# Modulated block: two-direction chunked recurrent attention, gating unit, routed experts

A Trainium2 kernel in Tile, and a series of changes to it. Each change is traced through the code, then its result is given.

The kernel normalises and modulates a latent and a context sequence, projects them with weights streamed by `WStream` and split into high and low `F32R` parts, and prepares keys, values and decays per column tile `ct` for two directions. Results of this preparation that do not stay on chip are queued in `spills` and written to DRAM by `flush()` on `SY`, which also issues the weight loads. A chunked recurrence, gated branches, an output projection and a top-64 expert routing stage follow. Most SBUF tiles come from the pool `big` under three tags: `w` (3 slots), mainly for raw weights, `s` (11) and `k4` (35), while PSUM tiles share eight banks. Semaphores and slot grants are generated, so a first write that finds no free slot waits until an earlier tile of its tag has had its last reader.

## The inputs

The reference program's inputs, by name, type and shape:

~~~text
x: float32 [1, 512, 1024]
c: float32 [1, 1024]
ctx: float32 [1, 256, 1024]
c_ctx: float32 [1024]
ada_w: float32 [1, 1024, 6144]
ada_b: float32 [1, 6144]
w_in: float32 [1, 1024, 7552]
shift_conv: float32 [1, 3, 3456]
w0: float32 [1, 2, 1024]
w2: float32 [1, 2, 64, 1024]
a0: float32 [1, 2, 1024]
a2: float32 [1, 2, 64, 1024]
g2: float32 [1, 128, 1024]
k_k: float32 [1, 1024]
k_a: float32 [1, 1024]
r_k: float32 [1, 16, 64]
lnx_g: float32 [1, 1024]
lnx_b: float32 [1, 1024]
sgu_ln_g: float32 [1, 1024]
sgu_ln_b: float32 [1, 1024]
sgu_w: float32 [1, 8, 128, 128]
sgu_b: float32 [1, 8, 128]
w_branch_a: float32 [1, 1024, 1024]
w_branch_b: float32 [1, 1024, 1024]
w_out: float32 [1, 1024, 1024]
ln1_g: float32 [1, 1024]
ln1_b: float32 [1, 1024]
router_w: float32 [1, 1024, 16]
exp_w1: float32 [1, 16, 1024, 2048]
exp_w3: float32 [1, 16, 1024, 2048]
exp_w2: float32 [1, 16, 2048, 1024]
ln2_g: float32 [1, 1024]
ln2_b: float32 [1, 1024]
~~~

## The kernel

This version passes the check below. Parts that the changes do not touch are left out, as marked.

~~~python
from contextlib import ExitStack
import concourse.bass as bass
import concourse.tile as tile
from concourse import mybir
from concourse._compat import with_exitstack
F32 = mybir.dt.float32
F32R = mybir.dt.float32r
I32 = mybir.dt.int32
AF = mybir.ActivationFunctionType
OP = mybir.AluOpType
AX = mybir.AxisListType
PSUM = bass.MemoryType.PSUM
DRAM = bass.MemoryType.DRAM
D = 1024
KT = 8
TL = 512
TC = 256
TT = TL + TC
C = 64
NCX = TC // C
NCL = TL // C
NC = NCX + NCL
NE = 16
FF = 2048
ALPHA = 2.0 ** 0.25
LN_EPS = 1e-5
GN_EPS = 64e-5
DEC = float(__import__("math").exp(-0.5))
BUFS = {"w": 3, "s": 11, "k4": 35}
PC = {}
_n = 0
for _k, _w in (("w0", 16), ("a0", 16), ("k_k", 8), ("k_a", 8), ("lnx_g", 8), ("lnx_b", 8), ("r_k", 8),
               ("shift", 81), ("ada_b", 16)):
    PC[_k] = _n
    _n += _w
NPC = _n
ROWS = ["sgu_ln_g", "sgu_ln_b", "sgu_b", "ln1_g", "ln1_b", "ln2_g", "ln2_b"]
@with_exitstack
def block_kernel(es: ExitStack, tc, x, ctx, cT, ada_w, ada_b, pc, rows, w_ch, w_vs, w2, a2, g2, sgu_w,
                 wba, wbb, w_out, rw, e1, e3, e2, out):
    nc = tc.nc
    V, S, G, PE, SY = nc.vector, nc.scalar, nc.gpsimd, nc.tensor, nc.sync
    cp = es.enter_context(tc.tile_pool(name="const", bufs=1))
    sm = es.enter_context(tc.tile_pool(name="small", bufs=2))
    big = es.enter_context(tc.tile_pool(name="big", bufs=1))
    pp = es.enter_context(tc.tile_pool(name="ps", bufs=8, space=PSUM))
    dp = es.enter_context(tc.tile_pool(name="dr", bufs=1, space=DRAM))
    es.enter_context(tc.manual_schedule())
    cnt = [0]
    def nm(p):
        cnt[0] += 1
        return f"{p}{cnt[0]}"
    def T(shape, name="t", dt=F32, tag="k4"):
        return big.tile(shape, dt, name=nm(name), tag=tag, bufs=BUFS[tag])
    def P(name="p"):
        return pp.tile([128, 512], F32, name=nm(name), tag="ps")
    def mm(o, l, r, start=True, stop=True):
        PE.matmul(o, l, r, start=start, stop=stop, skip_group_check=True)
    def mm3(o, l, r, start, stop):
        mm(o, l[0], r[0], start, False)
        mm(o, l[0], r[1], False, False)
        mm(o, l[1], r[0], False, stop)
    cTt = cp.tile([128, KT, 2], F32, name="cTt")
    SY.dma_start(cTt, cT)
    pcol = cp.tile([128, NPC], F32, name="pcol")
    SY.dma_start(pcol, pc)
    def col(name, i):
        j = PC[name] + i
        return pcol[:, j:j + 1]
    jp = T([128, 128], "jp", I32)
    G.iota(jp, pattern=[[1, 128]], base=0, channel_multiplier=-1)
    ident = cp.tile([128, 128], F32, name="ident")
    V.tensor_scalar(ident, jp, 0.0, None, op0=OP.is_equal)
    bones = cp.tile([128, 128], F32, name="bones")
    V.memset(bones, 0.0)
    V.memset(bones[0:64, 0:64], 1.0)
    V.memset(bones[64:128, 64:128], 1.0)
    jd = T([128, 64], "jd", I32)
    js = T([128, 64], "js", I32)
# ... lines 80 to 82 left out
    mS = cp.tile([128, 64], F32, name="mS")
    mF = cp.tile([128, 64], F32, name="mF")
    mR = cp.tile([128, 64], F32, name="mR")
    V.tensor_scalar(mS, jd, 0.0, None, op0=OP.is_gt)
    V.tensor_scalar(mF, jd, 0.0, None, op0=OP.is_ge)
    V.tensor_scalar(mR, js, 63.0, None, op0=OP.is_lt)
    rmask = T([128, TT], "rmask")
    G.memset(rmask, 1.0)
    G.memset(rmask[:, ::C], 0.0)
    iotas = cp.tile([128, 64], F32, name="iotas")
    G.iota(iotas, pattern=[[1, 64]], base=0, channel_multiplier=0, allow_small_or_imprecise_dtypes=True)
    omka = cp.tile([128, KT], F32, name="omka")
    V.tensor_scalar(omka, pcol[:, PC["k_a"]:PC["k_a"] + 8], -1.0, 1.0, op0=OP.mult, op1=OP.add)
    gC = cp.tile([128, 2, NC, KT], F32, name="gC")
    def rstd(v, n, eps):
        a = sm.tile([128, n], F32, name=nm("rv"), tag=f"rv{n}")
        y = sm.tile([128, n], F32, name=nm("ry"), tag=f"ry{n}")
        t = sm.tile([128, n], F32, name=nm("rt"), tag=f"rt{n}")
        V.tensor_scalar(a, v, eps, None, op0=OP.add)
        S.activation(t, a, AF.Sqrt)
        V.reciprocal(y, t)
        V.tensor_mul(t, y, y)
        V.tensor_mul(t, t, a)
        V.tensor_scalar(t, t, -0.5, 1.5, op0=OP.mult, op1=OP.add)
        V.tensor_mul(y, y, t)
        return y
    def ln_stats(xt, mv):
        st = sm.tile([128, 2, 6], F32, name=nm("st"), tag="st")
        for h in range(2):
            V.bn_stats(st[:, h, :], xt[:, h * 512:h * 512 + 512])
        V.bn_aggr(mv, st)
    def split(t, shape, eng=None):
        h = T(shape, "H", F32R)
        l = T(shape, "L", F32R)
        S.activation(h, t, AF.Copy)
        (eng or G).tensor_tensor(l, t, h.bitcast(F32), OP.subtract)
        return h, l
    class WStream:
        def __init__(self, srcs, ahead=3, pre=1, eng=None, plain=None):
            self.srcs, self.ahead, self.pre, self.eng = srcs, ahead, pre, eng
            self.raw, self.hl, self.plain = {}, {}, plain or {}
            self.nl = self.ns = 0
        def load_to(self, n):
            while self.nl < min(n, len(self.srcs)):
                t = T([128, 1024], "w", tag="w")
                SY.dma_start(t, self.srcs[self.nl])
                self.raw[self.nl] = t
                self.nl += 1
        def step(self):
            n = self.ns
            self.load_to(n + 1 + self.ahead)
            t = self.raw.pop(n)
            if n in self.plain:
                self.plain[n](t)
            else:
                self.hl[n] = split(t, [128, 1024], self.eng)
            self.ns += 1
        def get(self, n):
            while self.ns <= n:
                self.step()
            want = self.pre
            while self.ns < len(self.srcs) and len(self.hl) < 1 + want:
                self.step()
            return self.hl.pop(n)
    sP = cp.tile([128, KT, 32], F32, name="sP")
    V.memset(sP, 0.0)
    S.activation(sP[:, :, 0:2], cTt, AF.Silu)
    md = cp.tile([128, 2, KT, 2], F32, name="md")
    adab_col = pcol[:, PC["ada_b"]:PC["ada_b"] + 16].rearrange("p (a b) -> p a b", a=2)
    xts = []
    mv6 = cp.tile([128, 6, 2], F32, name="mv6")
    for i in range(6):
        xt = T([128, D], "x")
        SY.dma_start(xt, ctx[i * 128:(i + 1) * 128, :] if i < 2 else x[(i - 2) * 128:(i - 1) * 128, :])
        xts.append(xt)
    def ada_load(n, tag="k4"):
        ws = []
        for q in range(4):
            w = T([128, 2, 512], "adaw", tag=tag)
            SY.dma_start(w, ada_w[:, 2 * q:2 * q + 2, n * 512:(n + 1) * 512])
            ws.append(w)
        return ws
    def ada_chunk(ws):
        p = P("ada")
        for k in range(KT):
            g = k % 4
            mm(p[32 * g:32 * g + 32, :], sP[:, k, :], ws[k // 2][:, k % 2, :], start=(k < 4), stop=(k >= 4))
        a = T([128, 512], "adao")
        S.activation(a, p, AF.Copy)
        return a
    aw = [ada_load(n) for n in range(4)]
    for i in range(6):
        ln_stats(xts[i], mv6[:, i, :])
    r6 = rstd(mv6[:, :, 1], 6, LN_EPS)
    for i in range(6):
        V.tensor_scalar(xts[i], xts[i], mv6[:, i, 0:1], r6[:, i:i + 1], op0=OP.subtract, op1=OP.mult)
    for n in range(4):
        a = ada_chunk(aw[n])
        p = P("adt")
        for b in range(4):
            PE.transpose(p[:, b * 128:b * 128 + 128], a[:, b * 128:b * 128 + 128], ident)
        which, b0 = divmod(n * 4, 8)
        dst = md[:, which, b0:b0 + 4, :]
        V.tensor_reduce(dst, p.rearrange("p (b g m) -> p b m g", b=4, g=4)[:, :, 0:2, :], AX.X, OP.add)
        V.tensor_tensor(dst, dst, adab_col[:, which, b0:b0 + 4, None].to_broadcast([128, 4, 2]), OP.add)
        if which == 1:
            V.tensor_scalar(dst, dst, 1.0, None, op0=OP.add)
    zorder = [24, 25, 26]
    for ct in range(KT):
        zorder += [8 + ct, 16 + ct, ct]
    zorder += [27 + g for g in range(8)]
    wsrc = [w_ch[t].rearrange("p k n -> p (k n)") for t in zorder]
    ZV = 27
    wsrc[ZV:ZV] = [w_vs[n, :, 2 * q:2 * q + 2, :].rearrange("p a b -> p (a b)") for n in range(2) for q in range(4)]
    ZU = ZV + 8
    ZG = ZU + 8
    plain, late = {}, {"row": [], "wi": 0}
    for j in range(KT):
        for q, t in enumerate((w_ch[43 + j], wbb[j], w_ch[35 + j])):
            wsrc.append(t.rearrange("p k n -> p (k n)"))
            for k in range(4 * j + (0, 1, 3)[q], 4 * j + (1, 3, 4)[q]):
                plain[len(wsrc)] = lambda w, k=k: ada_part(k, w)
                wsrc.append(ada_w[:, k % 8, 2048 + (k // 8) * 1024:3072 + (k // 8) * 1024])
    ZG1, ZG2, ZGN = 2, 5, 7
    zw = WStream(wsrc, ahead=2, pre=2, plain=plain)
    zw.load_to(3)
    w2p, a2p = [], []
    for d in range(2):
        for lst, src, nme in ((w2p, w2, "w2p"), (a2p, a2, "a2p")):
            t = T([128, D], nme)
            G.memset(t[64 - 64 * d:128 - 64 * d, :], 0.0)
            SY.dma_start(t[64 * d:64 * d + 64, :], src[d])
            lst.append(t)
    zw.step()
    hL = [[T([128, 2, TL], "hL", F32R, tag="s") for _ in range(4)] for _ in range(2)]
    hC = [[T([128, 4, TC], "hC", F32R) for _ in range(2)] for _ in range(2)]
    def hl(k):
        return hL[0][k // 2][:, k % 2, :], hL[1][k // 2][:, k % 2, :]
    def hc(k):
        return hC[0][k // 4][:, k % 4, :], hC[1][k // 4][:, k % 4, :]
    for k in range(KT):
        for (dst, i0, n, j) in ((hl(k), 2, 4, 0), (hc(k), 0, 2, 1)):
            p = P("ht")
            w = n * 128
            for i in range(n):
                PE.transpose(p[:, i * 128:i * 128 + 128], xts[i0 + i][:, k * 128:k * 128 + 128], ident)
            t = T([128, TL], "hf")
            V.tensor_scalar(t[:, :w], p[:, :w], md[:, 1, k, j:j + 1], md[:, 0, k, j:j + 1], op0=OP.mult, op1=OP.add)
            S.activation(dst[0], t[:, :w], AF.Copy)
            G.tensor_tensor(dst[1], t[:, :w], dst[0].bitcast(F32), OP.subtract)
    def zmm(w, want_ctx):
        wh, wl = (t.rearrange("p (k n) -> p k n", k=KT) for t in w)
        pl = P("zl")
        pc_ = P("zc") if want_ctx else None
        for k in range(KT):
            st, sp = k == 0, k == KT - 1
            hh, hlo = hl(k)
            mm(pl, wh[:, k, :], hh, st, False)
            mm(pl, wh[:, k, :], hlo, False, False)
            if want_ctx:
                ch_, cl = hc(k)
                mm(pc_[:, :TC], wh[:, k, :], ch_, st, False)
                mm(pc_[:, :TC], wh[:, k, :], cl, False, False)
                mm(pc_[:, :TC], wl[:, k, :], ch_, False, sp)
            mm(pl, wl[:, k, :], hh, False, sp)
        return pl, pc_
    def shifted(n, want_ctx, name):
        t = zorder[n]
        pl, pc_ = zmm(zw.get(n), want_ctx)
        o = T([128, TT if want_ctx else TL], name)
        w0c, w1c, w2c = (col("shift", i * 27 + t) for i in range(3))
        for (pz, off, n) in ((pc_, 0, TC), (pl, TC if want_ctx else 0, TL)):
            if pz is None:
                continue
            S.activation(o[:, off:off + n], pz[:, :n], AF.Identity, scale=w1c)
            V.scalar_tensor_tensor(o[:, off + 1:off + n], pz[:, 0:n - 1], w0c, o[:, off + 1:off + n],
                                   op0=OP.mult, op1=OP.add)
            V.scalar_tensor_tensor(o[:, off:off + n - 1], pz[:, 1:n], w2c, o[:, off:off + n - 1],
                                   op0=OP.mult, op1=OP.add)
        return o
    dwt = shifted(0, True, "dw")
    S.activation(dwt, dwt, AF.Tanh)
    dat = shifted(1, True, "da")
    sdg = cp.tile([128, TL], F32, name="sdg")
    dg = shifted(2, False, "dg")
    S.activation(sdg, dg, AF.Sigmoid)
    Ad_ = dp.tile([2, KT, 128, NC, C], F32, name="Ald")
    Rd_ = dp.tile([2, KT, 128, NCL, C], F32, name="Rhd")
    Xd_ = dp.tile([2, KT, 128, NC, 2, C], F32, name="Xkd")
    Vd = [dp.tile([TT, D], F32, name=f"Vd{d}") for d in range(2)]
    Bd = dp.tile([KT, 128, TL], F32, name="Bd")
    spills = []
    def flush():
        for a, b in spills:
            SY.dma_start(a, b)
        spills.clear()
    def ch(ap):
        return ap.rearrange("p (c n) -> p c n", n=C)
    def both(l, r):
        p1, p2 = P("b1"), P("b2")
        mm(p1, l, r[:, TC:TT])
        mm(p2[:, :TC], l, r[:, 0:TC])
        return ((p2[:, :TC], slice(0, TC)), (p1, slice(TC, TT)))
    st_ = {}
    def z_k(ct):
        s = st_[ct] = {}
        s["k"] = shifted(3 + 3 * ct, True, "kt")
        s["sq"] = T([128, TT], "sq")
        S.activation(s["sq"], s["k"], AF.Square, scale=col("k_k", ct))
    def z_v(ct):
        vt = st_[ct]["v"] = shifted(4 + 3 * ct, True, "vt")
        vr = st_[ct]["vr"] = T([128, TT], "vr")
        V.tensor_copy(vr.rearrange("p (a b) -> p a b", b=128), vt.rearrange("p (a b) -> p a b", b=128)[:, :, ::-1])
    def z_r(ct):
        st_[ct]["r"] = shifted(5 + 3 * ct, False, "rt")
    def prep_a(ct, d):
        s = st_[ct]
        cs = slice(ct * 128, ct * 128 + 128)
        p2 = P("b2")
        ev = []
        for o, lst, src, bias, off in (("a", a2p, dat, "a0", 0), ("g", w2p, dwt, "w0", TC)):
            p = P("b1")
            mm(p, lst[d][:, cs], src[:, TC:])
            mm(p2[:, off:off + TC], lst[d][:, cs], src[:, :TC])
            ev.append((o, p, p2[:, off:off + TC], col(bias, d * 8 + ct)))
        for o, p, q, bias in ev:
            t = s[o, d] = T([128, TT], o)
            S.activation(t[:, TC:], p, AF.Sigmoid, bias=bias)
            S.activation(t[:, :TC], q, AF.Sigmoid, bias=bias)
    def prep_k(ct):
        s = st_[ct]
        rs = s["sq"]
        for p, sl_ in both(bones, rs):
            V.tensor_scalar(rs[:, sl_], p, 1e-12, None, op0=OP.max)
        S.activation(rs, rs, AF.Ln)
        S.activation(rs, rs, AF.Exp, scale=-0.5)
        V.scalar_tensor_tensor(rs, s["k"], col("k_k", ct), rs, op0=OP.mult, op1=OP.mult)
        s["kk"] = rs
    def prep_v(ct):
        s = st_[ct]
        cs = slice(ct * 128, ct * 128 + 128)
        for d, src in enumerate((s["v"], s.pop("vr"))):
            vs = T([128, 6, 128], "vs", tag="s")
            for lo, n in ((0, 4), (4, 2)):
                p = P("vT")
                for i in range(n):
                    t0 = (lo + i) * 128
                    PE.transpose(p[:, i * 128:i * 128 + 128], src[:, t0:t0 + 128], ident)
                S.activation(vs[:, lo:lo + n, :], p[:, :n * 128].rearrange("p (a b) -> p a b", a=n), AF.Copy)
            spills.append((Vd[d][:, cs].rearrange("(a p) n -> p a n", p=128), vs))
    def prep_b(ct, d):
        s = st_[ct]
        kt, rt, kk, a, sg = s["k"], s["r"], s["kk"], s["a", d], s["g", d]
        def rv(ap):
            return ap[:, ::-1] if d else ap
        kd = T([128, TT], "kd")
        V.tensor_scalar(kd, a, col("k_a", ct), omka[:, ct:ct + 1], op0=OP.mult, op1=OP.add)
        V.tensor_mul(kd, kd, kt)
        G.tensor_mul(a, a, kk)
        L = T([128, TT], "L")
        V.tensor_tensor_scan(L, rmask, rv(sg), 0.0, OP.mult, OP.add)
        Ge = T([128, NC, C + 1], "Ge")
        G.memset(Ge[:, :, 0:1], 1.0)
        S.activation(Ge[:, :, 1:], ch(L), AF.Exp, scale=-DEC)
        S.activation(L, L, AF.Exp, scale=DEC)
        V.tensor_copy(gC[:, d, :, ct], Ge[:, :, C])
        if d == 0:
            rk = T([128, TL], "rk")
            V.scalar_tensor_tensor(rk, rt, col("r_k", ct), kd[:, TC:], op0=OP.mult, op1=OP.mult)
            s["rk"] = rk
        ro = T([128, NCL, C], "ro")
        if d == 0:
            G.tensor_mul(ro, Ge[:, NCX:, 1:], ch(rt))
        else:
            G.tensor_mul(ro, Ge[:, 0:NCL, 0:C][:, ::-1, ::-1], ch(rt))
        V.tensor_mul(sg, L, rv(kd))
        V.tensor_mul(L, L, rv(a))
        al = T([128, NC, C], "al")
        V.tensor_mul(al, Ge[:, :, 0:C], ch(rv(kk)) if d == 0 else ch(kk)[:, ::-1, ::-1])
        spills.append((Ad_[d, ct], al))
        spills.append((Rd_[d, ct], ro))
        for e in range(2):
            h = slice(e * 64, e * 64 + 64)
            spills.append((Xd_[d, ct, h, :, e, :], ch(L)[h]))
            spills.append((Xd_[d, ct, h, :, 1 - e, :], ch(sg)[h]))
    def prep_bonus(ct):
        s = st_[ct]
        pb = P("bon")
        mm(pb, bones, s["rk"])
        bo = T([128, TL], "bo")
        V.tensor_mul(bo, pb, s["v"][:, TC:])
        spills.append((Bd[ct], bo))
    vg = []
    def z_vs(n, i):
        if i == 0:
            st_["ws"] = [zw.get(ZV + 4 * n + q) for q in range(4)]
        if n == 0:
            vg.append(T([128, D], "vg"))
        p = P("zv")
        for k in range(KT):
            hh, hlo = (t[:, i * 128:i * 128 + 128] for t in hl(k))
            wh, wl = (t.rearrange("p (a b) -> p a b", a=2)[:, k % 2, :] for t in st_["ws"][k // 2])
            mm3(p, (hh, hlo), (wh, wl), k == 0, k == KT - 1)
        S.activation(vg[i][:, n * 512:n * 512 + 512], p, AF.Gelu)
    for ct in range(KT):
        z_k(ct)
        if ct > 1:
            prep_bonus(ct - 2)
            st_.pop(ct - 2)
        if ct > 0:
            prep_a(ct - 1, 0)
            prep_k(ct - 1)
        z_v(ct)
        if ct > 0:
            prep_v(ct - 1)
            prep_b(ct - 1, 0)
        z_r(ct)
        if ct > 0:
            prep_a(ct - 1, 1)
            prep_b(ct - 1, 1)
        flush()
    prep_bonus(KT - 2)
    st_.pop(KT - 2)
    prep_a(KT - 1, 0)
    prep_k(KT - 1)
    for i in range(4):
        z_vs(0, i)
        if i == 0:
            prep_v(KT - 1)
    prep_b(KT - 1, 0)
    prep_bonus(KT - 1)
    prep_a(KT - 1, 1)
    prep_b(KT - 1, 1)
    st_.pop(KT - 1)
    for i in range(4):
        z_vs(1, i)
    flush()
    st_.pop("ws")
    steps = [(0, s) for s in range(NCX)] + [(1, s) for s in range(NCL)]
    nst = len(steps)
    def cidx(si, d):
        lat, s = steps[si]
        n = NCL if lat else NCX
        return lat, (n - 1 - s if d else s)
    def uidx(si, d):
        lat, c = cidx(si, d)
        c += NCX if lat else 0
        return NC - 1 - c if d else c
    Asd = dp.tile([nst // 2, 2, 2, 2, 2, KT, 32, 32], F32, name="Asd")
    Xsd = dp.tile([nst // 2, 2, 2, 2, 2, KT, 32, 32], F32, name="Xsd")
    Xpd = dp.tile([nst // 2, 2, 2, 2, KT, 32, 32], F32, name="Xpd")
    tmpi = [cp.tile([128, 256], F32, name=f"tmpi{i}") for i in range(2)]
    AL, XX, AP_, TP, X1, BK, RO, UV, SV = {}, {}, {}, {}, {}, {}, {}, {}, {}
    def halves(e):
        return (slice(0, 64), slice(64, 128)) if e == 0 else (slice(64, 128), slice(0, 64))
    def prep_load(si):
        for d in range(2):
            u = uidx(si, d)
            al = T([128, 2, KT, C], "al")
            xx = T([128, KT, 2, C], "xx")
            for e in range(2):
                own, oth = halves(e)
                G.memset(al[oth, e], 0.0)
                SY.dma_start(al[own, e], Ad_[d, :, own, u, :].rearrange("c p n -> p c n"))
            SY.dma_start(xx.rearrange("p c s n -> p c (s n)"),
                         Xd_[d, :, :, u].rearrange("c p s n -> p c (s n)"))
            AL[si, d], XX[si, d] = al, xx
    def prep(si, d):
# ... lines 451 to 465 left out
    def wave_out(si):
        w, s = divmod(si, 2)
        av = AP_[si].rearrange("p d c i -> p (d c) i")
        for e in range(2):
            for h in range(2):
                r0 = e * 64 + h * 32
                SY.dma_start(Asd[w, h, s, e].rearrange("d c j i -> j (d c) i"), av[r0:r0 + 32, :, h * 32:h * 32 + 32])
    RS = 6
    inv = {"gen": None}
    def pump(n):
        while n > 0 and inv["gen"] is not None:
            if next(inv["gen"], None) is None:
                inv["gen"] = None
            n -= 1
    def rank1(eng, Dt, X, tm, r0, j, m):
        n = 31 - j
        tv = tm[:, :m * n].rearrange("p (m i) -> p m i", m=m)
        eng.tensor_tensor(tv, Dt[:, j, None, j + 1:].to_broadcast([128, m, n]),
                          X[:, 0:m, j:j + 1].to_broadcast([128, m, n]), OP.mult)
        eng.tensor_tensor(X[:, 0:m, j + 1:], X[:, 0:m, j + 1:], tv, OP.subtract)
    def wave(w):
        Dt = T([128, 32, 32], "Dt")
        SY.dma_start(Dt, Asd[w].rearrange("h s e d c j i -> (h s e d c) j i"))
        X = T([128, 32, 32], "Xt")
        xa, xb = X[:, :RS], X[:, RS:]
        G.memset(X, 0.0)
        G.memset(X.rearrange("p a b -> p (a b)")[:, ::33], 1.0)
        for j in range(RS, 31):
            rank1(G, Dt, xb, tmpi[1], RS, j, j + 1 - RS)
        def gen():
            for j in range(31):
                rank1(V, Dt, xa, tmpi[0], 0, j, min(j + 1, RS))
                yield 1
        inv["gen"] = gen()
        inv["t"] = (w, Dt, X)
    def wave_done():
        pump(99)
        w, Dt, X = inv.pop("t")
        V.tensor_copy(Dt[0:64], X[0:64].rearrange("p m i -> p i m"))
        SY.dma_start(Xsd[w].rearrange("h s e d c m i -> (h s e d c) m i"), X)
        SY.dma_start(Xpd[w].rearrange("s e d c m i -> (s e d c) m i"), Dt[0:64])
    st_tp = {}
    def wave_in(si):
        w, s = divmod(si, 2)
        tp, x1 = st_tp["tp", si % 4], st_tp["x1", si % 2]
        TP[si], X1[si] = tp, x1
        tv = tp.rearrange("p d c i -> p (d c) i")
        for e in range(2):
            for h in range(2):
                r0 = e * 64 + h * 32
                SY.dma_start(tv[r0:r0 + 32, :, h * 32:h * 32 + 32], Xsd[w, h, s, e].rearrange("d c m i -> m (d c) i"))
            SY.dma_start(x1[e * 64:e * 64 + 32, e].rearrange("p d c i -> p (d c) i"),
                         Xpd[w, s, e].rearrange("d c m i -> m (d c) i"))
    def statics():
        for i in range(4):
            st_tp["tp", i] = T([128, 2, KT, C], "tp", tag="s")
            G.memset(st_tp["tp", i], 0.0)
        for i in range(2):
            st_tp["x1", i] = T([128, 2, 2, KT, 32], "x1", tag="s")
            G.memset(st_tp["x1", i], 0.0)
        st_tp["o1"] = T([128, 2, 2, KT, 32], "o1", tag="s")
        G.memset(st_tp["o1"], 0.0)
        for d in range(2):
            st_tp["zn", d] = T([128, 2, KT, C], "zn", tag="s")
            G.memset(st_tp["zn", d], 0.0)
    def row(i, tag="k4"):
        t = T([128, D], "row", tag=tag)
        SY.dma_start(t, rows[i:i + 1, :].to_broadcast([128, D]))
        return t
    Mo = dp.tile([4, 128, D], F32, name="Mo")
# ... lines 536 to 539 left out
    def ada_part(k, w):
        wi, k = divmod(k, 8)
        if k == 0:
            SY.dma_start(adb[0:1, :], ada_b[2 * wi:2 * wi + 2, :].rearrange("a n -> (a n)")[None, :])
            late["a"] = T([128, D], "adacc")
        a = late["a"]
        V.scalar_tensor_tensor(a, w, sP[:, k, 0:1], adb if k == 0 else a, op0=OP.mult, op1=OP.add)
        if k == 7:
            late["row"].append(a)
    sg_g, sg_b, sb_r = row(0), row(1), row(2)
    swt = T([128, 8, 128], "swt")
    SY.dma_start(swt, sgu_w)
    mv4 = cp.tile([128, 4, 2], F32, name="mv4")
# ... lines 553 to 562 left out
    def u_z(g):
        pl, _ = zmm(zw.get(ZU + g), False)
        ug[g] = T([128, TL], "u")
        S.activation(ug[g], pl, AF.Gelu)
    def u_s(g):
# ... lines 568 to 575 left out
        H, L = ysH[g // 2][:, g % 2, :], ysL[g // 2][:, g % 2, :]
# ... lines 577 to 583 left out
    Md = dp.tile([KT, 128, TL], F32, name="Md")
    Gd = dp.tile([KT, 128, TL], F32, name="Gd")
    def ada_row(wi):
        a = late["row"].pop(0)
        m = T([128, D], "mod")
        for h in range(2):
            hs = slice(h * 512, h * 512 + 512)
            p = P("adr")
            mm(p, ones, a[:, hs])
            S.activation(m[:, hs], p, AF.Identity, bias=1.0 if wi == 2 else 0.0)
        spills.append((Mo[wi], m))
    prep_load(0)
    prep_load(1)
    for j in range(KT):
        z0 = ZG + ZGN * j
        zw.eng = V
        pl, _ = zmm(zw.get(z0), False)
        gs = T([128, TL], "gs")
        S.activation(gs, pl, AF.Sigmoid)
        wh, wl = (t.rearrange("p (k n) -> p k n", k=KT) for t in zw.get(z0 + ZG1))
        p = P("bb")
        for k in range(KT):
            mm3(p, (wh[:, k, :], wl[:, k, :]), (ysH[k // 2][:, k % 2, :], ysL[k // 2][:, k % 2, :]), k == 0, k == KT - 1)
        V.tensor_mul(gs, gs, p)
        pl, _ = zmm(zw.get(z0 + ZG2), False)
        ga = T([128, TL], "ga")
        S.activation(ga, pl, AF.Sigmoid)
        flush()
        spills.append((Md[j], gs))
        spills.append((Gd[j], ga))
        if j == 1:
            for s in range(2):
                for d in range(2):
                    prep(s, d)
        if j == 2:
            wave_out(0)
            wave_out(1)
            wave(0)
        if j > 3:
            pump(8)
        if late["row"]:
            ada_row(late["wi"])
            late["wi"] += 1
    flush()
    statics()
    wave_done()
    wave_in(0)
    wave_in(1)
    def level(si):
        ap, tp, x1, o1 = AP_.pop(si), TP[si], X1.pop(si), st_tp["o1"]
        for d in range(2):
            p = P("l1")
            pv = p[:, :256].rearrange("p (c n) -> p c n", n=32)
            for e in range(2):
                r0 = e * 64 + 32
                for ct in range(KT):
                    mm(pv[r0:r0 + 32, ct], ap[:, d, ct, 32:64], x1[:, e, d, ct, :])
            for e in range(2):
                r0 = e * 64 + 32
                S.activation(o1[r0:r0 + 32, e, d], pv[r0:r0 + 32], AF.Copy, scale=-1.0)
        for d in range(2):
            p = P("l2")
            pv = p[:, :256].rearrange("p (c n) -> p c n", n=32)
            for e in range(2):
                for ct in range(KT):
                    mm(pv[e * 64:e * 64 + 32, ct], o1[:, e, d, ct, :], tp[:, d, ct, 32:64])
            for e in range(2):
                r0 = e * 64
                S.activation(tp[r0:r0 + 32, d, :, 32:64], pv[r0:r0 + 32], AF.Copy)
    def vload(dst, si, d):
        lat, c = cidx(si, d)
        t0 = (TC if lat else 0) + (c ^ d) * C
        src = Vd[d][t0:t0 + C, :].rearrange("t (c e n) -> t c e n", c=KT, e=2)
        SY.dma_start(dst[64:128, 0], src[:, :, 0, :])
        SY.dma_start(dst[0:64, 1], src[:, :, 1, :])
    def sv_load(si):
        for d in range(2):
            SV[si, d] = T([128, 2, KT, C], "sv")
            vload(SV[si, d], si, d)
    def uv_load(si):
        for d in range(2):
            lat, c = cidx(si, d)
            UV[si, d] = T([128, 2, KT, C], "uv")
            vload(UV[si, d], si, d)
            if lat:
                ro = RO[si, d] = T([128, 2, KT, C], "ro")
                for e in range(2):
                    own, oth = halves(e)
                    G.memset(ro[oth, e], 0.0)
                    SY.dma_start(ro[own, e], Rd_[d, :, own, c, :].rearrange("c p n -> p c n"))
    def keys_t(si):
        for d in range(2):
            bk = BK[si, d] = T([128, KT, 2, C], "bk")
            xx = XX[si, d]
            for b in range(2):
                p = P("bk")
                for q in range(4):
                    PE.transpose(p[:, q * 128:q * 128 + 128], xx[:, 4 * b + q].rearrange("p s n -> p (s n)"), ident)
                S.activation(bk[:, 4 * b:4 * b + 4], p.rearrange("p (c e n) -> p c e n", c=4, e=2), AF.Copy)
    yt = [None] * 4
    QS = {}
    def zed(si, d):
        al, sv, zn = AL.pop((si, d)), SV[si, d], st_tp["zn", d]
        zp = P("zp").rearrange("p (c n) -> p c n", c=KT)
        for e in range(2):
            for ct in range(KT):
                mm(zp[halves(e)[0], ct], al[:, e, ct, :], sv[:, e, ct, :])
        S.activation(zn[0:64, 0], zp[0:64], AF.Copy, scale=-1.0)
        S.activation(zn[64:128, 1], zp[64:128], AF.Copy, scale=-1.0)
    def you(si, d):
        tp, uv, zn = TP[si][:, d], UV[si, d], st_tp["zn", d]
        up = P("up").rearrange("p (c n) -> p c n", c=KT)
        for e in range(2):
            for ct in range(KT):
                mm(up[halves(e)[0], ct], tp[:, ct, :], zn[:, e, ct, :])
        S.activation(uv[0:64, 0], up[0:64], AF.Copy)
        S.activation(uv[64:128, 1], up[64:128], AF.Copy)
    def state(si, d):
        bk, sv, uv, svn = BK.pop((si, d)), SV[si, d], UV[si, d], SV[si + 1, d]
        u = uidx(si, d)
        sp = P("sp").rearrange("p (c n) -> p c n", c=KT)
        for e in range(2):
            for ct in range(KT):
                mm(sp[halves(e)[0], ct], bk[:, ct, e, :], uv[:, e, ct, :])
        for e in range(2):
            own, _ = halves(e)
            V.tensor_tensor(svn[own, e], sp[own], sv[own, e], OP.add)
            V.tensor_tensor(svn[own, e], svn[own, e], gC[own, d, u, :, None].to_broadcast([64, KT, C]), OP.mult)
    def query(si, d):
        xx, ro = XX.pop((si, d)), RO[si, d]
        qs = QS[si, d] = T([128, 2, KT, C], "qs", tag="w")
        mq = mR if d else mF
        for b in range(2):
            p = P("qs").rearrange("p (c e n) -> p e c n", c=4, e=2)
            for q in range(4):
                ct = 4 * b + q
                mm(p[:, :, q], xx[:, ct].rearrange("p s n -> p (s n)"), ro[:, :, ct, :])
            for e in range(2):
                V.tensor_tensor(qs[:, e, 4 * b:4 * b + 4, :], p[:, e], mq[:, None, :].to_broadcast([128, 4, C]), OP.mult)
    def why(si, d):
# ... lines 724 to 729 left out
        for b in range(2):
# ... lines 731 to 738 left out
            if first:
                S.activation(dst, p[hs], AF.Copy)
            else:
                V.tensor_tensor(dst, dst, p[hs], OP.add)
    sv_load(0)
# ... lines 744 to 750 left out
    def run_step(si):
# ... lines 752 to 779 left out
        if lat:
# ... lines 781 to 784 left out
            pump(6)
        else:
            pump(12)
            for d in range(2):
# ... lines 789 to 800 left out
    YA, MG = {}, {}
    HALF = ((1, 2), (0, 3))
    def gnorm(i):
        yv = yt[i].rearrange("p (h n) -> p h n", n=64)
        mu = sm.tile([128, 16], F32, name=nm("gm"), tag="gm")
        vr = sm.tile([128, 16], F32, name=nm("gv"), tag="gv")
        V.tensor_reduce(mu, yv, AX.X, OP.add)
        V.tensor_scalar(mu, mu, 1.0 / 64, None, op0=OP.mult)
        V.tensor_tensor(yv, yv, mu[:, :, None].to_broadcast([128, 16, 64]), OP.subtract)
        sq = T([128, 16, 64], "gsq")
        S.activation(sq, yv, AF.Square)
        V.tensor_reduce(vr, sq, AX.X, OP.add)
        V.tensor_scalar(vr, vr, 1.0 / 64, None, op0=OP.mult)
        rg = rstd(vr, 16, GN_EPS)
        V.tensor_tensor(yv, yv, rg[:, :, None].to_broadcast([128, 16, 64]), OP.mult)
    def readout(half):
        H = [T([128, 4, 256], "yAH", F32R) for _ in range(2)]
        L = [T([128, 4, 256], "yAL", F32R) for _ in range(2)]
        YA[half] = (H, L)
        for o, i in enumerate(HALF[half]):
            bo = T([128, KT, 128], "bo")
            SY.dma_start(bo, Bd[:, :, i * 128:i * 128 + 128].rearrange("c p n -> p c n"))
            for b in range(2):
                p = P("yT").rearrange("p (a n) -> p a n", a=4)
                pg = P("gg").rearrange("p (a n) -> p a n", a=4)
                t = T([128, 4, 128], "yf")
                for q in range(4):
                    ct = 4 * b + q
                    PE.transpose(p[:, q, :], yt[i][:, ct * 128:ct * 128 + 128], ident)
                    mm(pg[:, q, :], st_tp["g2"][:, ct * 128:ct * 128 + 128], sdg[:, i * 128:i * 128 + 128])
                for q in range(4):
                    ct = 4 * b + q
                    S.activation(t[:, q, :], p[:, q, :], AF.Identity, scale=col("lnx_g", ct), bias=col("lnx_b", ct))
                V.tensor_add(t, t, bo[:, 4 * b:4 * b + 4, :])
                V.tensor_mul(t, t, pg)
                hd, ld = H[b][:, :, o * 128:o * 128 + 128], L[b][:, :, o * 128:o * 128 + 128]
                S.activation(hd, t, AF.Copy)
                V.tensor_tensor(ld, t, hd.bitcast(F32), OP.subtract)
    def branch_a(half):
        H, L = YA.pop(half)
        gb = []
        for src in (Gd, Md):
            for b in range(2):
                t = T([128, 4, 256], "gb")
                for o, i in enumerate(HALF[half]):
                    SY.dma_start(t[:, :, o * 128:o * 128 + 128],
                                 src[4 * b:4 * b + 4, :, i * 128:i * 128 + 128].rearrange("c p n -> p c n"))
                gb.append(t)
        aws = WStream([wba[j].rearrange("p k n -> p (k n)") for j in range(KT)], ahead=2, pre=1)
        mH = [T([128, 4, 256], "mgH", F32R) for _ in range(2)]
        mL = [T([128, 4, 256], "mgL", F32R) for _ in range(2)]
        MG[half] = (mH, mL)
        for j in range(KT):
            wh, wl = (t.rearrange("p (k n) -> p k n", k=KT) for t in aws.get(j))
            p = P("ba")[:, :256]
            for k in range(KT):
                mm3(p, (wh[:, k, :], wl[:, k, :]), (H[k // 4][:, k % 4, :], L[k // 4][:, k % 4, :]), k == 0, k == KT - 1)
            t = T([128, 256], "mt")
            V.tensor_mul(t, gb[j // 4][:, j % 4, :], p)
            V.tensor_add(t, t, gb[2 + j // 4][:, j % 4, :])
            hd = mH[j // 4][:, j % 4, :]
            S.activation(hd, t, AF.Copy)
            V.tensor_tensor(mL[j // 4][:, j % 4, :], t, hd.bitcast(F32), OP.subtract)
    x1t, h2t = {}, {}
    aff = cp.tile([128, 4, NE], F32, name="aff")
    def norm(t, g, b, eg, eb):
        mv = sm.tile([128, 2], F32, name=nm("mv"), tag="mv")
        ln_stats(t, mv)
        r = rstd(mv[:, 1:2], 1, LN_EPS)
        return mv, r
    def out_proj(half):
        mH, mL = MG.pop(half)
        R = st_tp
# ... lines 874 to 894 left out
            V.tensor_mul(h, h, R["sc2"])
            V.tensor_add(h, h, R["sh2"])
            h2t[i] = h
    def router(i):
        h = h2t[i]
        hT = T([128, KT, 128], "h2T")
        for b in range(2):
            p = P("h2T")
            for q in range(4):
                PE.transpose(p[:, q * 128:q * 128 + 128], h[:, (4 * b + q) * 128:(4 * b + q + 1) * 128], ident)
            S.activation(hT[:, 4 * b:4 * b + 4, :], p.rearrange("p (a b) -> p a b", a=4), AF.Copy)
        p = P("lg")
        for k in range(KT):
            mm(p[:, :NE], hT[:, k, :], st_tp["rw"][:, k, :], start=(k == 0), stop=(k == KT - 1))
        mx = sm.tile([128, 1], F32, name=nm("mx"), tag="mx")
        V.tensor_reduce(mx, p[:, :NE], AX.X, OP.max, negate=True)
        sme = sm.tile([128, 1], F32, name=nm("sme"), tag="sme")
        S.activation(aff[:, i, :], p[:, :NE], AF.Exp, bias=mx, accum_out=sme)
        V.reciprocal(sme, sme)
        V.tensor_scalar(aff[:, i, :], aff[:, i, :], sme, None, op0=OP.mult)
        p = P("aT")
        PE.transpose(p[:NE, :128], aff[:, i, :], ident)
        V.tensor_copy(st_tp["affT"][:, i * 128:i * 128 + 128], p[:NE, :128])
    for si in range(nst):
        run_step(si)
        if si == nst - 3:
            st_tp["g2"] = T([128, D], "g2", tag="s")
            SY.dma_start(st_tp["g2"], g2)
            for i in HALF[0]:
                gnorm(i)
        if si == nst - 2:
            readout(0)
    for i in HALF[1]:
        gnorm(i)
    branch_a(0)
    wos = WStream([w_out[k * 128:(k + 1) * 128, :] for k in range(KT)])
    wos.step()
    readout(1)
    st_tp["wo"] = [wos.get(k) for k in range(KT)]
    st_tp["gt1"] = T([128, D], "gt1", tag="s")
    SY.dma_start(st_tp["gt1"], Mo[0])
    st_tp["l1g"], st_tp["l1b"] = row(3, "s"), row(4, "s")
    st_tp["sh2"] = T([128, D], "sh2", tag="s")
    SY.dma_start(st_tp["sh2"], Mo[1])
    st_tp["sc2"] = T([128, D], "sc2", tag="s")
    SY.dma_start(st_tp["sc2"], Mo[2])
    st_tp["rw"] = T([128, KT, NE], "rw", tag="s")
    SY.dma_start(st_tp["rw"], rw)
    affT = st_tp["affT"] = T([NE, TL], "affT", tag="s")
    out_proj(0)
    branch_a(1)
    for i in HALF[0]:
        router(i)
    out_proj(1)
    for i in HALF[1]:
        router(i)
    wk = T([NE, TL], "wk")
    m8 = cp.tile([NE, 8], F32, name="m8")
    V.tensor_copy(wk, affT)
    for _ in range(8):
        V.max(m8, wk)
        V.match_replace(wk, m8, wk, -1.0)
    on16 = T([NE, TL], "on16")
    G.memset(on16, 1.0)
    V.tensor_scalar(wk, wk, 0.0, None, op0=OP.is_lt)
    slot = T([NE, TL], "slot")
    V.tensor_tensor_scan(slot, on16, wk, 0.0, OP.mult, OP.add)
    V.tensor_mul(slot, slot, wk)
    V.tensor_scalar(slot, slot, -1.0, None, op0=OP.add)
    sl = cp.tile([128, 4, NE], F32, name="sl")
    oh, og = [], []
    for i in range(4):
        p = P("sT")
# ... lines 968 to 970 left out
        V.tensor_tensor(o, iotas[:, None, :].to_broadcast([128, NE, 64]),
                        sl[:, i, :, None].to_broadcast([128, NE, 64]), OP.is_equal)
        oh.append(o)
    for i in range(4):
        o2 = T([128, NE, 64], "og")
        G.tensor_tensor(o2, oh[i], aff[:, i, :, None].to_broadcast([128, NE, 64]), OP.mult)
        og.append(o2)
    xe = {}
    def gather(e0):
# ... lines 980 to 992 left out
    for e in range(NE):
        if e % 2 == 1 and e + 1 < NE:
            gather(e + 1)
        X = xe[e]
# ... lines 997 to 1035 left out
        for i in range(4):
            for n in range(2):
# ... lines 1038 to 1040 left out
                if e == 1:
                    V.tensor_copy(acc[i][:, ns], p)
                else:
                    V.tensor_add(acc[i][:, ns], acc[i][:, ns], p)
    gt2 = T([128, D], "gt2")
    SY.dma_start(gt2, Mo[3])
    l2g, l2b = row(5), row(6)
    for i in range(4):
        V.tensor_mul(acc[i], acc[i], gt2)
# ... lines 1050 to 1055 left out
def _layout(i):
    import numpy as np
    g = {k: np.asarray(v) for k, v in i.items()}
    def pcols(a):
        return np.ascontiguousarray(a).reshape(-1, 128).T
    def blocks(w):
        k, n = w.shape
        return np.ascontiguousarray(w.reshape(k // 128, 128, n // 128, 128).transpose(2, 1, 0, 3))
# ... lines 1064 to 1070 left out
    pc = np.concatenate([
        pcols(g["w0"][0]), pcols(g["a0"][0]), pcols(g["k_k"][0]), pcols(g["k_a"][0]), pcols(g["lnx_g"][0]),
        pcols(g["lnx_b"][0]), pcols(g["r_k"][0]), pcols(sw), pcols(ada_b[:2048])], axis=1)
    return {
# ... lines 1075 to 1096 left out
def kernel(**inputs):
# ... lines 1098 to 1102 left out
    for name, a in _layout(inputs).items():
        a = np.ascontiguousarray(a)
        arrays[f"in_{name}"] = a
        args.append(nc.dram_tensor(f"in_{name}", a.shape, mybir.dt.from_np(a.dtype), kind="ExternalInput").ap())
    o = nc.dram_tensor("out_0_dram", (512, 1024), F32, kind="ExternalOutput").ap()
# ... lines 1108 to 1112 left out
~~~

## The check

Each version is built for the chip and then run in the instruction-level simulator with its race detector on. The run must end, and the outputs must be finite and agree with the reference within bounds. A version can fail by a data race (a PSUM bank conflict among them), a semaphore race, a deadlock, NaN or inf, wrong values, a read of memory that it has not written, or a refusal by the build. The simulator fills memory that was never written with NaN and refuses most reads of bytes that still belong to an earlier tile. Tile gives a tile its slot at its first write; tiles of one tag take their slots in the order in which the code first writes them, while other ready work may be reordered; a deadlock over slots is found when the kernel is built.

## Change 1, to the kernel above

~~~diff
--- before.py
+++ after.py
@@ -295,24 +295,24 @@
         V.tensor_copy(vr.rearrange("p (a b) -> p a b", b=128), vt.rearrange("p (a b) -> p a b", b=128)[:, :, ::-1])
     def z_r(ct):
         st_[ct]["r"] = shifted(5 + 3 * ct, False, "rt")
-    def prep_a(ct, d):
+    def prep_a(ct):
         s = st_[ct]
         cs = slice(ct * 128, ct * 128 + 128)
-        p2 = P("b2")
-        ev = []
-        for o, lst, src, bias, off in (("a", a2p, dat, "a0", 0), ("g", w2p, dwt, "w0", TC)):
-            p = P("b1")
-            mm(p, lst[d][:, cs], src[:, TC:])
-            mm(p2[:, off:off + TC], lst[d][:, cs], src[:, :TC])
-            ev.append((o, p, p2[:, off:off + TC], col(bias, d * 8 + ct)))
-        for o, p, q, bias in ev:
-            t = s[o, d] = T([128, TT], o)
-            S.activation(t[:, TC:], p, AF.Sigmoid, bias=bias)
-            S.activation(t[:, :TC], q, AF.Sigmoid, bias=bias)
-    def prep_k(ct):
-        s = st_[ct]
+        for d in range(2):
+            s["a", d] = T([128, TT], "a")
+            s["g", d] = T([128, TT], "sg")
+        for o, lst, src, bias in (("a", a2p, dat, "a0"), ("g", w2p, dwt, "w0")):
+            for d in range(2):
+                p = P("b1")
+                mm(p, lst[d][:, cs], src[:, TC:])
+                S.activation(s[o, d][:, TC:], p, AF.Sigmoid, bias=col(bias, d * 8 + ct))
+            p = P("b2")
+            for d in range(2):
+                mm(p[:, d * TC:d * TC + TC], lst[d][:, cs], src[:, :TC])
+                S.activation(s[o, d][:, :TC], p[:, d * TC:d * TC + TC], AF.Sigmoid, bias=col(bias, d * 8 + ct))
         rs = s["sq"]
-        for p, sl_ in both(bones, rs):
+        pr = both(bones, rs)
+        for p, sl_ in pr:
             V.tensor_scalar(rs[:, sl_], p, 1e-12, None, op0=OP.max)
         S.activation(rs, rs, AF.Ln)
         S.activation(rs, rs, AF.Exp, scale=-0.5)
@@ -322,7 +322,7 @@
         s = st_[ct]
         cs = slice(ct * 128, ct * 128 + 128)
         for d, src in enumerate((s["v"], s.pop("vr"))):
-            vs = T([128, 6, 128], "vs", tag="s")
+            vs = T([128, 6, 128], "vs")
             for lo, n in ((0, 4), (4, 2)):
                 p = P("vT")
                 for i in range(n):
@@ -390,28 +390,23 @@
             prep_bonus(ct - 2)
             st_.pop(ct - 2)
         if ct > 0:
-            prep_a(ct - 1, 0)
-            prep_k(ct - 1)
+            prep_a(ct - 1)
+            prep_v(ct - 1)
         z_v(ct)
         if ct > 0:
-            prep_v(ct - 1)
             prep_b(ct - 1, 0)
         z_r(ct)
         if ct > 0:
-            prep_a(ct - 1, 1)
             prep_b(ct - 1, 1)
-        flush()
+        flush() if ct > 1 else None
     prep_bonus(KT - 2)
     st_.pop(KT - 2)
-    prep_a(KT - 1, 0)
-    prep_k(KT - 1)
+    prep_a(KT - 1)
+    prep_v(KT - 1)
     for i in range(4):
         z_vs(0, i)
-        if i == 0:
-            prep_v(KT - 1)
     prep_b(KT - 1, 0)
     prep_bonus(KT - 1)
-    prep_a(KT - 1, 1)
     prep_b(KT - 1, 1)
     st_.pop(KT - 1)
     for i in range(4):
~~~

The change folds prep_k into a two-direction prep_a, runs prep_v before z_v, gives vs the tag k4 and skips flush() at ct 1. Two things are to be checked: whether the 35 k4 slots admit every first write while both directions' a and sg and the unflushed spills are held, and whether the first half of the shared "b2" bank stays intact when the second direction's mm starts there.

At `prep_a(1)` with `ct` 2, k4 holds 11 long-lived tiles: `rmask`, two `w2p`, two `a2p`, `dwt`, `dat`, four `hC`. Index 1 adds kt, sq, vt, vr, rt (16). The skipped `flush()` leaves ten tiles of index 0 in `spills`: two `vs` and, per direction, `al`, `ro`, `L`, `sg` (26). `bo`, the new kt and sq, and splits 10 and 11 kept by `pre=2` make 33. Both `a` tiles are written first: 35. The first `sg` is the 36th.

The spills leave only by the `flush()` ending `ct` 2. On `SY`, `z_r(2)`'s load of source 15 stands ahead of it, and the w slots hold sources 12, 13, 14. Source 12 is freed by its split in `z_v(2)`, whose `S.activation(h, t, AF.Copy)` sits behind the `sg` activation on ScalarE's FIFO queue. The circle closes.

In "b2" each half gets one `mm` with start and stop. The second start clears written bits, not data (the Trainium skill, "PSUM — Partial Sum Buffer"), so the first half survives. In the `g` pass that `mm` waits for the first half's activation, itself behind `sg`, so splits 10 and 11 stay unread.

Verdict: it deadlocks.

Result: the version deadlocked.

~~~text
DeadlockException: Deadlock detected!
Tile w228_1237 (needed by I-1238, InstDMACopy from kernel.py::128) is waiting for a slot of tag 'w' of pool 'big' (bufs=3); all of that tag's slots are held by w178_975, w188_1027, w215_1153.
Tile sg198_1097 (needed by I-1113, InstActivation from kernel.py::308) is waiting for a slot of tag 'k4' of pool 'big' (bufs=35); all of that tag's slots are held by H179_977, H189_1029, L173_960, L180_978, L184_1014, L190_1030, a197_1096, a199_1098, a2p52_275, a2p54_281, al177_973, al187_1025, bo196_1094, da115_554, dw109_490, hC65_296, hC66_297, hC67_298, hC68_299, kt145_825, kt193_1083, rmask4_95, ro176_969, ro186_1021, rt182_1006, sg148_835, sg150_837, sq146_832, sq194_1090, vr171_954, vs159_869, vs162_880, vt170_947, w2p51_272, w2p53_278.
[cut]
~~~

## Change 2, to the kernel above

~~~diff
--- before.py
+++ after.py
@@ -621,9 +621,8 @@
             wave(0)
         if j > 3:
             pump(8)
-        if late["row"]:
-            ada_row(late["wi"])
-            late["wi"] += 1
+        if j % 2:
+            ada_row(j // 2)
     flush()
     statics()
     wave_done()
@@ -928,7 +927,7 @@
         gnorm(i)
     branch_a(0)
     wos = WStream([w_out[k * 128:(k + 1) * 128, :] for k in range(KT)])
-    wos.step()
+    wos.load_to(3)
     readout(1)
     st_tp["wo"] = [wos.get(k) for k in range(KT)]
     st_tp["gt1"] = T([128, D], "gt1", tag="s")
~~~

The change calls ada_row(j // 2) at every odd j instead of whenever late["row"] is filled, and before readout(1) replaces wos.step() with wos.load_to(3). Two things are to be checked: whether late["row"] holds the finished adacc tile for that index at each odd j, and whether the w and k4 slots can still be granted in order with the first w_out split coming after readout(1).

Each j has seven sources: weights at offsets 0, 2, 5 and `ada_part` sources at 1, 3, 4, 6. The eighth part of a row sits at offset 6 of an odd j. With `pre=2`, `zw.get(z0 + ZG1)` steps until splits 2, 5 and the next j's 0 are held, which passes offset 6; at j = 7 it runs to the end of `srcs`, over offset 6. An even j reaches no `ada_part` source past the next j's offset 1, the fifth part. So at odd j `late["row"]` holds one tile, of row 0, 1, 2 or 3, equal to `j // 2`.

`branch_a(0)` has split all eight `aws` sources, so `load_to(3)` gets its three w slots and writes no k4 tile. The `bo` loads of `readout(1)` follow on `SY` unblocked. In `wos.get(0)` the load of source 3 waits for source 0, freed by split 0 on `S` and `G`, which needs no later DMA. Step n repeats this with source n + 3. In k4, `MG[0]` holds 4, `YA[1]` 4 and the eight w_out splits 16: 24 of 35, and `bo` and `yf` are freed inside `readout(1)`, which now runs with two k4 tiles fewer than before, since split 0 comes after it.

Verdict: it passes the check.

Result: the version passed the check.

## Change 3, to the kernel above

~~~diff
--- before.py
+++ after.py
@@ -204,7 +204,7 @@
                 plain[len(wsrc)] = lambda w, k=k: ada_part(k, w)
                 wsrc.append(ada_w[:, k % 8, 2048 + (k // 8) * 1024:3072 + (k // 8) * 1024])
     ZG1, ZG2, ZGN = 2, 5, 7
-    zw = WStream(wsrc, ahead=2, pre=2, plain=plain)
+    zw = WStream(wsrc, ahead=2, pre=1, plain=plain)
     zw.load_to(3)
     w2p, a2p = [], []
     for d in range(2):
@@ -295,24 +295,24 @@
         V.tensor_copy(vr.rearrange("p (a b) -> p a b", b=128), vt.rearrange("p (a b) -> p a b", b=128)[:, :, ::-1])
     def z_r(ct):
         st_[ct]["r"] = shifted(5 + 3 * ct, False, "rt")
-    def prep_a(ct, d):
+    def prep_a(ct):
         s = st_[ct]
         cs = slice(ct * 128, ct * 128 + 128)
-        p2 = P("b2")
-        ev = []
-        for o, lst, src, bias, off in (("a", a2p, dat, "a0", 0), ("g", w2p, dwt, "w0", TC)):
-            p = P("b1")
-            mm(p, lst[d][:, cs], src[:, TC:])
-            mm(p2[:, off:off + TC], lst[d][:, cs], src[:, :TC])
-            ev.append((o, p, p2[:, off:off + TC], col(bias, d * 8 + ct)))
-        for o, p, q, bias in ev:
-            t = s[o, d] = T([128, TT], o)
-            S.activation(t[:, TC:], p, AF.Sigmoid, bias=bias)
-            S.activation(t[:, :TC], q, AF.Sigmoid, bias=bias)
-    def prep_k(ct):
-        s = st_[ct]
+        for d in range(2):
+            s["a", d] = T([128, TT], "a")
+            s["g", d] = T([128, TT], "sg")
+        for o, lst, src, bias in (("a", a2p, dat, "a0"), ("g", w2p, dwt, "w0")):
+            for d in range(2):
+                p = P("b1")
+                mm(p, lst[d][:, cs], src[:, TC:])
+                S.activation(s[o, d][:, TC:], p, AF.Sigmoid, bias=col(bias, d * 8 + ct))
+            p = P("b2")
+            for d in range(2):
+                mm(p[:, d * TC:d * TC + TC], lst[d][:, cs], src[:, :TC])
+                S.activation(s[o, d][:, :TC], p[:, d * TC:d * TC + TC], AF.Sigmoid, bias=col(bias, d * 8 + ct))
         rs = s["sq"]
-        for p, sl_ in both(bones, rs):
+        pr = both(bones, rs)
+        for p, sl_ in pr:
             V.tensor_scalar(rs[:, sl_], p, 1e-12, None, op0=OP.max)
         S.activation(rs, rs, AF.Ln)
         S.activation(rs, rs, AF.Exp, scale=-0.5)
@@ -390,28 +390,23 @@
             prep_bonus(ct - 2)
             st_.pop(ct - 2)
         if ct > 0:
-            prep_a(ct - 1, 0)
-            prep_k(ct - 1)
+            prep_a(ct - 1)
+            prep_v(ct - 1)
         z_v(ct)
         if ct > 0:
-            prep_v(ct - 1)
             prep_b(ct - 1, 0)
         z_r(ct)
         if ct > 0:
-            prep_a(ct - 1, 1)
             prep_b(ct - 1, 1)
-        flush()
+        flush() if ct > 1 else None
     prep_bonus(KT - 2)
     st_.pop(KT - 2)
-    prep_a(KT - 1, 0)
-    prep_k(KT - 1)
+    prep_a(KT - 1)
+    prep_v(KT - 1)
     for i in range(4):
         z_vs(0, i)
-        if i == 0:
-            prep_v(KT - 1)
     prep_b(KT - 1, 0)
     prep_bonus(KT - 1)
-    prep_a(KT - 1, 1)
     prep_b(KT - 1, 1)
     st_.pop(KT - 1)
     for i in range(4):
~~~

The change lowers pre of zw to 1, folds prep_k into a two-direction prep_a, moves prep_v before z_v and skips flush() at ct 1, with vs still tagged s. Two things are to be checked: whether the k4 tiles held at once, both directions' a and sg included, fit 35 slots, and whether each vs gets an s slot beside hL without waiting on a spill issued later.

At `prep_a(1)` with `ct` 2, k4 holds 11 long-lived tiles (`rmask`, two `w2p`, two `a2p`, `dwt`, `dat`, four `hC`), five of index 1 (kt, sq, vt, vr, rt), eight unflushed ones of index 0 (`al`, `ro`, `L`, `sg` per direction), `bo`, the new kt and sq, and the one split, 10, that `pre=1` keeps: 29. Two `a` and two `sg` make 33, so `prep_a(1)` fits 35.

Tag s has 11 slots and `hL` keeps eight. The two `vs` of `prep_v(0)` wait in `spills`, since `ct` 1 does not flush: 10. The first `vs` of `prep_v(1)` is the 11th; the second needs a slot that only the `flush()` ending `ct` 2 frees. Ahead of that flush on `SY` stands `z_r(2)`'s load of source 14, with sources 11, 12, 13 in the w slots. Source 11 is freed by its split in `z_v(2)`, whose `S.activation` queues on ScalarE behind the one writing that `vs`. The circle closes.

`L` of `prep_b(1, 0)` would be a 36th k4 tile, but it follows `z_v(2)`, which cannot finish.

Verdict: it deadlocks.

Result: the version deadlocked.

~~~text
DeadlockException: Deadlock detected!
Tile w225_1231 (needed by I-1232, InstDMACopy from kernel.py::128) is waiting for a slot of tag 'w' of pool 'big' (bufs=3); all of that tag's slots are held by w175_969, w185_1021, w212_1147.
Tile vs209_1136 (needed by I-1142, InstActivation from kernel.py::331) is waiting for a slot of tag 's' of pool 'big' (bufs=11); all of that tag's slots are held by hL57_288, hL58_289, hL59_290, hL60_291, hL61_292, hL62_293, hL63_294, hL64_295, vs156_863, vs159_874, vs206_1125.
If the tiles on a line above must be live at the same time, raise bufs= for their tag or give some of them another tag.
  line 1103, in kernel: with tile.TileContext(nc) as tc:
~~~

## Change 4, to the kernel above

~~~diff
--- before.py
+++ after.py
@@ -322,7 +322,7 @@
         s = st_[ct]
         cs = slice(ct * 128, ct * 128 + 128)
         for d, src in enumerate((s["v"], s.pop("vr"))):
-            vs = T([128, 6, 128], "vs", tag="s")
+            vs = T([128, 6, 128], "vs")
             for lo, n in ((0, 4), (4, 2)):
                 p = P("vT")
                 for i in range(n):
~~~

The change allocates the two transposed value tiles vs of prep_v from tag k4 instead of tag s. Two things are to be checked: whether the ct loop's k4 first writes all get slots while both vs tiles stay held in spills until flush(), and whether the same is true at prep_v(KT - 1), where the st_["ws"] splits, vg and prep_b's tiles share the 35 slots before the final flush().

In iteration ct, `prep_b(ct - 1, 0)` finds 11 long-lived tiles (`rmask`, two `w2p`, two `a2p`, `dwt`, `dat`, four `hC`), kt, sq, vt, vr of ct, kt, sq, vt, rt, a, g of ct - 1, `bo`, two `vs` and two splits of two tiles: 28. `kd`, `L`, `Ge`, `rk`, `ro` make 33. The split in `z_r` also peaks at 33. In `prep_b(ct - 1, 1)`, `Ge` is a 36th and waits. `SY` needs nothing from direction 1 for the first stores of `flush()`: `bo`, both `vs`, and direction 0's `al`, `ro`, `L`, `g` are already written, and the w load of `z_r` before them uses the slot freed by the split in `z_v(ct)`. Seven slots return; `Ge` and `ro` need two.

After the loop `hC` is free, leaving seven long-lived tiles. With kt, sq, vt, rt, a, g, `bo`, two `vs`, eight `st_["ws"]` tiles, four split ahead and four `vg`, the fourth `vg` is at most the 32nd. The eight are then freed, and the two `prep_b` calls peak at no more than 29 and 31. `z_vs(1, i)` holds 12 spilled tiles, four `vg` and 12 split tiles: 28. All fit 35.

Verdict: it passes the check.

Result: the version passed the check.
